# A change to a kernel

A Trainium2 kernel in raw Bass. Each change is traced through the code before it is run; then its result is given, and at the end why.

## The inputs

From the reference program:

~~~python
D_MODEL = 1024
BATCH = 1
SEQ = 512
DEPTH = 1
DEC_BATCH = 8
DEC_SEQ = 4
PAST_LEN = 4096
PAGE_SIZE = 128
GLA_HEADS = 4
GLA_DK = D_MODEL // 16
GLA_DV = D_MODEL // 8
GLA_QK = GLA_HEADS * GLA_DK
GLA_V = GLA_HEADS * GLA_DV
GLA_RANK = 16
GLA_TAU = 16.0
GLA_CHUNK = 64
M_HEADS = 4
M_DH = D_MODEL // 8
M_WIDTH = M_HEADS * M_DH
M_CHUNK = 64
CONV_W = 4
FORGET_BIAS = 3.0
R_WIDTH = D_MODEL // 2
R_BLOCKS = 8
R_BS = R_WIDTH // R_BLOCKS
R_C = 8.0
D_FF = 2816
FFN_CONV_W = 3
N_BRANCH = 3
EPS = 1e-6
IN_SIZES = (GLA_QK, GLA_QK, GLA_V, GLA_V, GLA_RANK,
            M_WIDTH, M_HEADS, M_HEADS, M_WIDTH,
            R_WIDTH, R_WIDTH,
            N_BRANCH * D_MODEL)
D_IN = sum(IN_SIZES)
D_BRANCH = GLA_V + M_WIDTH + R_WIDTH
kernel_name = 'hybrid_gla_mlstm_rglru_convffn_step'
~~~

The reference program's inputs, by name, type and shape:

~~~text
x_prompt: float32 [1, 512, 1024]
x_sample: float32 [8, 4, 1024]
state_gla_S: float32 [1, 8, 4, 64, 128]
state_mlstm_C: float32 [1, 8, 4, 128, 128]
state_mlstm_n: float32 [1, 8, 4, 128]
state_mlstm_m: float32 [1, 8, 4]
state_mlstm_conv: float32 [1, 8, 3, 512]
state_rglru_h: float32 [1, 8, 512]
state_rglru_conv: float32 [1, 8, 3, 512]
state_ffn_conv: float32 [1, 8, 2, 5632]
norm_mix_g: float32 [1, 1024]
w_in: float32 [1, 1024, 6680]
b_in: float32 [1, 6680]
w_gla_a2: float32 [1, 16, 256]
b_gla_a2: float32 [1, 256]
gla_norm_g: float32 [1, 512]
mlstm_conv_w: float32 [1, 4, 512]
mlstm_conv_b: float32 [1, 512]
w_mlstm_q: float32 [1, 4, 128, 128]
w_mlstm_k: float32 [1, 4, 128, 128]
w_mlstm_v: float32 [1, 4, 128, 128]
mlstm_norm_g: float32 [1, 512]
rglru_conv_w: float32 [1, 4, 512]
rglru_conv_b: float32 [1, 512]
w_rglru_r: float32 [1, 8, 64, 64]
b_rglru_r: float32 [1, 512]
w_rglru_i: float32 [1, 8, 64, 64]
b_rglru_i: float32 [1, 512]
rglru_lambda: float32 [1, 512]
w_branch: float32 [1, 1536, 1024]
w_out: float32 [1, 1024, 1024]
norm_ffn_g: float32 [1, 1024]
w_up: float32 [1, 1024, 5632]
ffn_conv_w: float32 [1, 3, 5632]
ffn_conv_b: float32 [1, 5632]
w_down: float32 [1, 2816, 1024]
norm_f_g: float32 [1024]
~~~

## The kernel

This version passes the check below. Parts that the changes do not touch are left out, as marked.

~~~python
from contextlib import ExitStack
import numpy as np
import concourse.bass as bass
from concourse import mybir
F32 = mybir.dt.float32
F32R = mybir.dt.float32r
ALU = mybir.AluOpType
ACT = mybir.ActivationFunctionType
X = mybir.AxisListType.X
P = 128
D_MODEL, SEQ, NB, LS = 1024, 512, 8, 4
TS = NB * LS
T = SEQ + TS
HT = T // 2
DK, DV, H = 64, 128, 4
# ... lines 16 to 18 left out
MCH = 128
NMC = SEQ // MCH
CW, FW = 4, 3
# ... lines 22 to 33 left out
PW = CW - 1 + SEQ
SW = CW - 1 + LS
PADM = PW + NB * SW
CONVM = PADM - (CW - 1)
# ... lines 38 to 50 left out
P_G2, P_GG, P_MG, P_MCW, P_MCB, P_RCW, P_RCB, P_BR, P_BI, P_LAM = 52, 60, 64, 68, 84, 88, 104, 108, 112, 116
P_FW, P_FB, P_A2 = 128, 128 + 3 * 2 * NF, 128 + 4 * 2 * NF
PAR_N = P_A2 + 2
# ... lines 54 to 64 left out
def layer(nc, io):
    ctx = ExitStack()
    with ctx:
        sems = {}
        def s(name):
            if name not in sems:
                sems[name] = ctx.enter_context(nc.semaphore("s_" + name))
            return sems[name]
        BASE = 16512
        def at(name, shape, off, dt=F32):
            return nc.alloc_sbuf_tensor_at(name, shape, dt, offset=BASE + off)
        def up32(n):
            return (n + 31) // 32 * 32
        TB = T * 4
        RXB = up32(4 * PADM * 4)
# ... lines 80 to 89 left out
        par = at("par", [P, PAR_N + KD], o + 1024)
# ... lines 91 to 95 left out
        kw = at("kw", [P, H, P], o)
        vt = at("vt", [P, H, P + 1], o + 2048)
        arg = at("arg", [P, H, P], o + 4128)
# ... lines 99 to 127 left out
        pm = at("pm", [P, 4, PADM], o)
        xs2 = at("xs2", [TS, D_MODEL], o)
        o += RXB
        w0 = o
        mcv = at("mcv", [P, H, T], o)
        mk = at("mk", [P, H, T], o + 4 * TB)
        mq = at("mq", [P, H, T], o + 8 * TB)
# ... lines 135 to 147 left out
        rt = [at(f"rt{i}", [P, PADM], w0 + 12288 + i * 2304) for i in range(6)]
# ... lines 149 to 164 left out
        sel = at("sel", [4, H, P], o + 2336)
        wa2 = at("wa2", [RANK, 2 * P], o + 4384)
        wq = at("wq", [P, 3, H, P], o + 5408)
        bd = at("bd", [P, 2, 4, P], o + 11552)
        ch = at("ch", [P, NB, P], o + 11552)
        cols = at("cols", [P, 5, 100], o + 15648)
        ecol = at("ecol", [P, 5, 68], o + 17664)
        rowb = at("rowb", [4, T], o + 19040)
# ... lines 173 to 179 left out
        ch_buf = [ch, at("ch1", [P, NB, P], w0 - RXB), at("ch2", [P, NB, P], w0 - RXB + 4096)]
# ... lines 181 to 184 left out
        mstat = sml[:, 116:126]
# ... lines 186 to 192 left out
        graw = at("graw", [KD, P], w0 + 24576)
        r64 = at("r64", [P, T], early + 4 * TB)
        h0raw = at("h0raw", [NB, 512], early + 5 * TB)
        nraw = at("nraw", [NB * H, P], early + 5 * TB + 2048)
        f0 = rest
        hh = at("hh", [P, NF, T], f0, F32R)
        hl = at("hl", [P, NF, T], f0 + NF * TB, F32R)
        fraw = at("fraw", [2 * NB, 2 * D_FF], w0)
        f1 = f0 + 2 * NF * TB
# ... lines 202 to 208 left out
        ssa = at("ssa", [P, T], f2 + 6016 + TB)
        fstat = at("fstat", [P, 10], f2 + 6016 + 2 * TB)
        assert BASE + f2 + 6016 + 2 * TB + 64 <= 229368
        fout = at("fout", [2 + 2 * NB, 2 * D_FF], 36864)
# ... lines 213 to 219 stand in the diff
        def halves(i):
            return pair(i).rearrange("p (a b) -> p a b", a=2)[:, :, 0:HT]
        def split(ap):
            return ap.rearrange("p (a b) -> p a b", a=2)
        def bank(i):
            return ps[:, i * 512:(i + 1) * 512]
        def sam(ap, width=SW):
# ... lines 227 to 233 stand in the diff
            return slice(CHUNK * k, CHUNK * (k + 1)) if k < NCH else slice(SEQ, T)
        def mcols(c):
            return slice(MCH * c, MCH * (c + 1)) if c < NMC else slice(SEQ, T)
        visits = {}
        def plan(u, part, *what):
            visits.setdefault((u, part), []).extend(what)
        plan(1, 0, ("a2", 0))
        plan(3, 0, ("decays", 0))
        plan(5, 0, ("rows", 0))
        plan(8, 0, ("gprep", 0))
        for k in range(NCH + 3):
            plan(10 + k, 0, ("gla", k))
        for h in range(H):
            plan(20 + h, 0, ("gd", h))
        plan(23, 0, ("csn", 0), ("rgc", 0))
        plan(24, 0, ("gfin", 0))
# ... lines 250 to 259 stand in the diff
            seq += [[("mA", c)], [("mB", c)], [("mC", c)]]
        seq += [[("mA", NMC)]]
        for h in range(H):
            seq += [[("sH", h)], [("sI", h)]]
        seq[-1].append(("sN", 0))
        seq += [[("mC", NMC)], [("mout", 0), ("mfin", 0)]]
        for slot, steps in zip(slots, seq):
            plan(*slot, *steps)
# ... lines 268 to 271 left out
        def _(sp):
# ... lines 273 to 314 left out
            for n, name in enumerate(("w_mlstm_q", "w_mlstm_k", "w_mlstm_v")):
                sp.dma_start(wq[:, n], io[name][0].rearrange("h d e -> d h e")).then_inc(s("wq_in"), 16)
# ... lines 317 to 324 left out
            for n in range(3):
                gates = tiles(w_in, C_GATE + GATE_OF[n] * D_MODEL, KD)
                rows_ = BRANCH_ROWS[n]
                outs = w_branch[rows_:rows_ + 512, :].rearrange("(k p) (m c) -> m p k c", p=P, c=P)
                u0 = U_GB + KD * n
                def pair_of_units(i):
                    for r in range(2):
# ... lines 332 to 334 left out
                        sp.dma_start(stage[:, slot, KT_IN:KT_GB], one(outs, i * 2 + r)).then_inc(s(f"branch{slot}"), 16)
# ... lines 336 to 369 left out
        def _(pool):
            done = [0]
            def then(ins):
                done[0] += 1
                ins.then_inc(s("pool_step"), 1)
                pool.wait_ge(s("pool_step"), done[0])
# ... lines 376 to 389 left out
            for t, v, fill in ((negs, 0.0, NEG), (caus, 1.0, 0.0)):
# ... lines 391 to 393 left out
                pick(view, ALU.is_ge, fill, 0, [[-LS, NB], [0, LS]], 1).then_inc(s("masks"), 1)
            then(pool.memset(blk[:], 1.0))
            then(pick(blk[:], ALU.is_ge, 0.0, 0, [[-LS, NB]], 1))
            pick(blk[:], ALU.is_ge, 0.0, LS - 1, [[LS, NB]], -1).then_inc(s("masks"), 1)
            then(pool.memset(blkc[:], 0.0))
            pick(blkc[:].rearrange("p a (b t) -> p a b t", t=LS), ALU.not_equal, 1.0, 0,
                 [[1, NB], [-1, NB], [0, LS]], 0).then_inc(s("masks"), 1)
            then(pool.memset(sel[:], 0.0))
            pick(sel[:], ALU.not_equal, 1.0, 0, [[-1, H], [0, P]], 1).then_inc(s("masks"), 1)
# ... lines 403 to 409 left out
        def _(pe):
            mm = nc.tensor.matmul
            def tr(out, in_, k):
                return nc.tensor.transpose(out, in_, ident[0:k, 0:k])
# ... lines 414 to 423 left out
            def unit(u, slot, dst, hi, lo):
                pe.wait_ge(s("lo"), u + 1)
                gemm(halves(dst), slot, 0, KT_IN, x_of(hi), x_of(lo)).then_inc(s("gemm"), 1)
            def start():
                pe.wait_ge(s("ident"), 1)
                pe.wait_ge(s("gain_in"), 16)
                tr(bank(7)[:, 0:KD], graw[:], KD).then_inc(s("par_tr"), 1)
# ... lines 431 to 451 left out
                tr(bank(4)[:, P + n1:PAR_N], praw[0:n2, 2, :], n2).then_inc(s("par_tr"), 1)
# ... lines 453 to 458 left out
                tr(bank(5)[:, 224:256], nraw[0:NB * H, :], NB * H).then_inc(s("par_tr"), 1)
            def v_a2(_):
                pe.wait_ge(s("evac"), 1)
                pe.wait_ge(s("wa2_m0_in"), 32)
                pe.wait_ge(s("par"), 2)
# ... lines 464 to 477 left out
            def v_gla(k):
# ... lines 479 to 486 left out
                if 1 <= k <= NCH + 1:
                    c = k - 1
                    n = CHUNK if c < NCH else TS
                    cs = prompt_cols(c)
# ... lines 491 to 507 left out
                if k <= NCH:
                    n = CHUNK if k < NCH else TS
                    cs = prompt_cols(k)
                    if k == 0:
                        pe.wait_ge(s("ke"), 1)
                        pe.wait_ge(s("evac"), U_MU)
                        pe.wait_ge(s("cols"), 1)
                        pe.wait_ge(s("ecol"), 1)
# ... lines 516 to 543 left out
            def v_cs(w):
# ... lines 545 to 549 left out
            def v_rg(i):
# ... lines 551 to 557 left out
                if i == 2:
                    pe.wait_ge(s("state_rows"), 2)
                for w in range(2):
                    for r in range(2):
                        n = CONVM // 2
                        ins = mm(bank(4 + 2 * w + r)[:, 0:n], bd[:, w, i, :], rt[i % 2][:, r * n:(r + 1) * n],
                                 start=True, stop=True)
                ins.then_inc(s("rg_mm"), 1)
            def v_rh(_):
                pe.wait_ge(s("or"), 4)
                pe.wait_ge(s("rg_copied"), 4)
# ... lines 569 to 586 stand in the diff
                if c == 0:
                    pe.wait_ge(s("mq"), H)
                    pe.wait_ge(s("mk"), H)
                else:
# ... lines 591 to 608 stand in the diff
                if c:
                    pe.wait_ge(s("mC"), c)
                else:
                    pe.wait_ge(s("ct0"), 1)
                for h in range(H):
                    ins = mm(bank(6 + h // 2)[:, (h % 2) * 129:(h % 2) * 129 + 129], mq[:, h, mcols(c)], ct[:, h, :],
                             start=True, stop=True)
                ins.then_inc(s("mB"), 1)
            def v_mC(c):
                n = MCH if c < NMC else TS
                pe.wait_ge(s("num"), c + 1)
                if c < NMC:
                    for h in range(H):
                        ins = mm(bank(4 + h // 2)[:, (h % 2) * 129:(h % 2) * 129 + 129], kw[:, h, :], vt[:, h, :],
                                 start=True, stop=True)
                    ins.then_inc(s("mU"), 1)
                pe.wait_ge(s("hn"), c + 1)
                for h in range(H):
                    ins = tr(bank(6)[:, h * P:h * P + n], ti[0:n, h, 0:P], n)
                ins.then_inc(s("m3"), 1)
# ... lines 629 to 635 stand in the diff
                for b in range(NB):
                    ins = tr(ps[:, 2048 + b * P:2048 + (b + 1) * P], ch_buf[h % 3][:, b, :], P)
                ins.then_inc(s("ch_tr"), 1)
            def v_sI(h):
# ... lines 640 to 643 left out
                for b in range(NB):
                    mm(bank(6)[0:TS, 0:129], qbm[:, b, :], cts[:, b, :], start=b == 0, stop=b == NB - 1)
                mm(bank(7)[0:TS, 0:129], pt[0:TS, h, 0:TS], vt[0:TS, h, :], start=True, stop=True)
                mm(bank(7)[:, 256:256 + NB], kw[0:TS, h, :], blk[:], start=True, stop=True)
                for g in range(2):
                    ins = mm(bank(4 + g), vt[0:TS, h, 0:P], kwb[:, 4 * g:4 * g + 4, :], start=True, stop=True)
                ins.then_inc(s("sI"), 1)
            def v_mout(_):
                pe.wait_ge(s("ch_new"), H)
                pe.wait_ge(s("m3_copied"), NMC + 1)
                for h in range(H):
                    tr(bank(4)[:, h * P:(h + 1) * P], ct[:, h, 0:P], P)
                tr(bank(5)[0:H, 0:P], ct[:, :, P], P)
                tr(bank(5)[0:NB * H, P:2 * P], nt, P).then_inc(s("state_tr"), 1)
# ... lines 658 to 664 stand in the diff
                    parts[what](k)
            def gb_unit(n, slot, hi, lo, u, between):
                pe.wait_ge(s("lo"), u + 1)
                if not isinstance(n, int) or n:
                    pe.wait_ge(s("gate_ev"), n)
                gemm(halves(0), slot, 0, KT_IN, x_of(xh), x_of(xl)).then_inc(s("gate_mm"), 1)
# ... lines 671 to 673 left out
                gemm(halves(1), slot, KT_IN, 4, x_of(hi), x_of(lo)).then_inc(s("gemm"), 1)
# ... lines 675 to 696 left out
            pe.wait_ge(s("state_rows"), 5)
            for j in range(KD):
# ... lines 699 to 702 left out
                tr(pair(2 + j % 2)[:, SEQ:T], xs2[:, j * P:(j + 1) * P], TS).then_inc(s("xt_tr"), 1)
# ... lines 704 to 766 left out
        def _(act):
            func = nc.scalar.activation
            done = [0]
            def then(ins):
                done[0] += 1
                ins.then_inc(s("act_step"), 1)
                act.wait_ge(s("act_step"), done[0])
            eps, one = cst[:, 0:1], cst[:, 1:2]
            outs = [0]
# ... lines 776 to 778 left out
            def hi(u):
# ... lines 780 to 787 left out
                func(whi[:, slot, 0:kt], stage[:, slot, 0:kt], ACT.Copy).then_inc(s("hi"), 1)
            def hi_at(k, u0, kt):
# ... lines 790 to 794 left out
                func(whi[:, slot, 0:kt], stage[:, slot, 0:kt], ACT.Copy).then_inc(s("hi"), 1)
            for t in range(4):
                act.dma_start(xtok[:, t, :], io["x_prompt"][0, t * P:(t + 1) * P, :]).then_inc(s(f"tokens{t}"), 16)
            act.dma_start(xtok[0:TS, 4, :], io["x_sample"].rearrange("b t d -> (b t) d")).then_inc(s("tokens4"), 16)
            act.wait_ge(s("cleared"), 2)
            func(cst[:, 3:4], one, ACT.Sqrt)
            for t in range(5):
# ... lines 802 to 811 stand in the diff
                func(xh[:, j, :], pair(j % 4)[:, 0:T], ACT.Copy, scale=par[:, P_G1 + j:P_G1 + j + 1]).then_inc(s("xh"), 1)
            def to_padded(dst, src, bias):
                func(dst[:, CW - 1:CW - 1 + HT], src[:, 0, :], ACT.Identity, bias=bias)
                func(dst[:, CW - 1 + HT:PW], src[:, 1, 0:SEQ - HT], ACT.Identity, bias=bias)
                return func(sam(dst[:, PW:PADM])[:, :, CW - 1:SW], src[:, 1, SEQ - HT:HT].rearrange("p (b t) -> p b t", t=LS),
                            ACT.Identity, bias=bias)
            def evac(u):
                src = halves(u % 2)
                act.wait_ge(s("gemm"), u + 1)
                if u == U_SMALL:
                    act.wait_ge(s("bsmall_in"), 48)
                    act.wait_ge(s("xl"), KD)
                    func(split(ga[:]), src[0:RANK], ACT.Identity, bias=cst[0:RANK, 2:3])
                    func(split(rowi[:]), src[32:32 + H], ACT.Identity, bias=cst[32:32 + H, 2:3])
                    ins = func(split(rowf[:, 0:T]), src[64:64 + H], ACT.Identity, bias=cst[64:64 + H, 2:3])
                elif u < U_MU:
                    i = u - U_QKV
                    if i == 0:
                        act.wait_ge(s("par"), 2)
# ... lines 831 to 852 left out
            def v_a2(_):
                act.wait_ge(s("a2"), 1)
                for j in range(2):
                    func(split(g1[:, j, :]), a2v[:, j], ACT.Abs, bias=par[:, P_A2 + j:P_A2 + j + 1]).then_inc(s("g_abs"), 1)
# ... lines 857 to 860 left out
                func(lz, lz, ACT.Exp, scale=-1.0).then_inc(s("lam"), 1)
                then(func(ra[:, 0:T], ra[:, 0:T], ACT.Exp, scale=-1.0))
                func(g1[:], g1[:], ACT.Ln, bias=one).then_inc(s("g_ln"), 1)
                func(ra[:, 0:T], ra[:, 0:T], ACT.Ln, bias=one[0:4]).then_inc(s("row_ln"), 1)
            def v_decays(_):
                act.wait_ge(s("bc"), 2)
                func(g1[:], bc[:], ACT.Exp, scale=1.0 / 16).then_inc(s("decays"), 1)
                func(kd[:], bc[:], ACT.Exp, scale=-1.0 / 16).then_inc(s("decays"), 1)
            def v_rows(_):
                act.wait_ge(s("cols"), 1)
                func(dcb, bank(5)[:, P:P + 48], ACT.Exp)
                func(ecol[:, 0:4, :], cols[:, 0:4, 32:100], ACT.Exp)
                func(ecol[0:TS, 4, :], cols[0:TS, 4, 32:100], ACT.Exp).then_inc(s("ecol"), 1)
                store(io["p_mlstm_m"].rearrange("l b h -> h (l b)"), rm[:, SEQ:SEQ + 1])
                store(io["s_mlstm_m"].rearrange("l b h -> h (l b)"), rm[:, SEQ + 5:SEQ + 5 * NB + 1:5])
            def v_gprep(_):
                act.wait_ge(s("out"), outs[0])
# ... lines 878 to 881 left out
                func(g1[:], g1[:], ACT.Exp, scale=1.0 / 16).then_inc(s("ee"), 1)
# ... lines 883 to 886 left out
            def v_gla(k):
                if k >= 2:
# ... lines 889 to 891 left out
                    func(gv[:, :, prompt_cols(c)], bank(7)[:, 0:H * CHUNK].rearrange("p (h t) -> p h t", h=H)[:, :, 0:n],
                         ACT.Copy).then_inc(s("t3_copied"), 1)
                if 1 <= k <= NCH + 1:
# ... lines 895 to 899 left out
                    func(ot[0:n], bank(6)[0:n].rearrange("p (h d) -> p h d", h=H), ACT.Copy).then_inc(s("ot"), 1)
                if k <= NCH:
# ... lines 902 to 905 left out
                    func(ket[0:n], bank(5)[0:n, 0:2 * P].rearrange("p (j d) -> p j d", j=2), ACT.Copy).then_inc(s("ket"), 1)
                    func(gvt[0:n], bank(4)[0:n].rearrange("p (h d) -> p h d", h=H), ACT.Copy).then_inc(s("gvt"), 1)
                if 1 <= k <= NCH + 1:
# ... lines 909 to 911 left out
                    func(grs[0:n], gsum[0:n], ACT.Sqrt, bias=eps[0:n], scale=1.0 / DV).then_inc(s("grs"), 1)
# ... lines 913 to 916 left out
            def v_cs(w):
                act.wait_ge(s("state_tr"), w + 1)
                r = rout[w]
                func(r[:], bank(4 + w)[0:27], ACT.Copy).then_inc(s("state_rows"), 1)
                act.wait_ge(s("state_rows"), w + 1)
# ... lines 922 to 924 left out
            def v_gfin(_):
                act.wait_ge(s("out"), outs[0])
                act.nop().then_inc(s("stored"), 1)
# ... lines 928 to 930 left out
            def v_rg(i):
# ... lines 932 to 934 left out
                c0 = CONVM // 2
                v = [pair(2 + w).rearrange("p (a b) -> p a b", a=2)[:, :, 0:c0] for w in range(2)]
                func(rt[2][:, 0:CONVM].rearrange("p (a b) -> p a b", a=2), v[0], ACT.Sigmoid, bias=par[:, P_BR + i:P_BR + i + 1])
                func(rt[3][:, 0:CONVM].rearrange("p (a b) -> p a b", a=2), v[1], ACT.Sigmoid, bias=par[:, P_BI + i:P_BI + i + 1])\
# ... lines 939 to 941 left out
                then(func(rt[2][:, 0:CONVM], rt[2][:, 0:CONVM], ACT.Tanh, scale=c4[:, i:i + 1]))
                func(rt[4][:, 0:CONVM], rt[2][:, 0:CONVM], ACT.Sqrt).then_inc(s("rg_u"), 1)
            def v_rh(_):
                act.wait_ge(s("out"), outs[0])
                act.wait_ge(s("state_tr"), 3)
                func(hrow[:], bank(4)[0:9], ACT.Copy).then_inc(s("state_rows"), 1)
# ... lines 948 to 981 stand in the diff
            def v_mB(c):
                rms_of(c, MCH)
            def v_mC(c):
                n = MCH if c < NMC else TS
                act.wait_ge(s("m3"), c + 1)
                func(mq[:, :, mcols(c)], bank(6).rearrange("p (h t) -> p h t", h=H)[:, :, 0:n], ACT.Copy)\
# ... lines 988 to 994 stand in the diff
                if h == 1:
                    act.wait_ge(s("ch_out"), 16)
                    act.dma_start(ch_buf[0][:], io["state_mlstm_C"][0].rearrange("b h v k -> h v b k")[3])\
# ... lines 998 to 1001 left out
                func(cts[:, :, 0:P], ps[:, 2048:3072].rearrange("p (b k) -> p b k", b=NB), ACT.Copy).then_inc(s("cts"), 1)
            def v_sI(h):
                act.wait_ge(s("ch_new"), h + 1)
                act.dma_start(io["s_mlstm_C"][0].rearrange("b h v k -> h v b k")[h], ch_buf[h % 3][:])\
                   .then_inc(s("ch_out"), 16)
            def v_sN(_):
                rms_of(NMC, TS)
            def v_mout(_):
                act.wait_ge(s("state_tr"), 4)
                act.wait_ge(s("hn"), NMC + 1)
                func(arg[:], bank(4).rearrange("p (h k) -> p h k", h=H), ACT.Copy).then_inc(s("state_rows"), 1)
                func(pt[0:NB * H, 0:2, :], bank(5)[0:NB * H, 0:2 * P].rearrange("p (a k) -> p a k", a=2), ACT.Copy)\
                    .then_inc(s("state_rows"), 1)
                act.wait_ge(s("state_rows"), 5)
                store(io["p_mlstm_C"][0, 0].rearrange("h v k -> v h k"), arg[:])
                store(io["p_mlstm_n"][0, 0], pt[0:H, 0, :])
                store(io["s_mlstm_n"][0].rearrange("b h k -> (b h) k"), pt[0:NB * H, 1, :])
            def v_mfin(_):
                act.wait_ge(s("ch_out"), 64)
                act.wait_ge(s("gated"), 1)
                func(omh[:], mq[:], ACT.Copy).then_inc(s("branch_hi"), 1)
# ... lines 1023 to 1029 stand in the diff
                    parts[what](k)
            for u in range(U_GB):
                act.wait_ge(s("gemm"), u + 1)
                hi(u + 2)
                evac(u)
                visit(u, 0)
            def gate(n, col):
# ... lines 1037 to 1039 left out
                func(split(sg[:]), halves(0), ACT.Sigmoid, bias=col).then_inc(s("gate_ev"), 1)
            for n in range(2 * KD):
                u = U_GB + n
                g = PB_GATE + GATE_OF[n // KD] * KD + n % KD
                gate(n, par[:, g:g + 1])
# ... lines 1045 to 1048 left out
            def gb_mlstm(i, r, hi_next):
# ... lines 1050 to 1052 left out
                func(mh[:, bass.ds(i * 2 + r, 1), :], mix[:, bass.ds(i * 2 + r, 1), :], ACT.Copy).then_inc(s("mh"), 1)
# ... lines 1054 to 1057 left out
            for r in range(2):
# ... lines 1059 to 1062 left out
                func(mh[:, 2 * i + r, :], mix[:, 2 * i + r, :], ACT.Copy).then_inc(s("mh"), 1)
            act.wait_ge(s("out"), outs[0])
            act.nop().then_inc(s("stored"), 1)
# ... lines 1066 to 1074 left out
            def up_hi(j):
# ... lines 1076 to 1078 left out
                func(dst[:, SEQ:T].rearrange("p (b t) -> p b t", t=LS),
                     fsam(hp[:, FPW:PADF])[:, :, 0:LS], ACT.Copy).then_inc(s("hh"), 1)
# ... lines 1081 to 1085 left out
            func(split(rstd[:]), halves(2), ACT.Sqrt, bias=eps, scale=1.0 / D_MODEL).then_inc(s("std"), 1)
# ... lines 1087 to 1100 left out
            for g in range(6):
                n = (8 if g < 5 else 2 * NF - 40) * P
                act.wait_ge(s("fns_tr"), g + 1)
                func(fout[:, 8 * g * P:8 * g * P + n], pair(2 + g % 2)[0:2 + 2 * NB, 0:n], ACT.Copy).then_inc(s("fout"), 1)
# ... lines 1105 to 1118 left out
            act.wait_ge(s("out"), outs[0])
        @block.vector
        def _(dve):
            v = nc.vector
            done = [0]
            def then(ins):
                done[0] += 1
                ins.then_inc(s("dve_step"), 1)
                dve.wait_ge(s("dve_step"), done[0])
            def conv(out, row, n, taps, w, b):
                then(v.tensor_scalar(out, row[:, 0:n], w(0), b, ALU.mult, ALU.add))
                for j in range(1, taps):
                    ins = v.scalar_tensor_tensor(out=out, in0=row[:, j:j + n], scalar=w(j), in1=out,
                                                 op0=ALU.mult, op1=ALU.add)
                    if j < taps - 1:
                        then(ins)
                return ins
# ... lines 1136 to 1147 left out
            v.tensor_copy(par[:, P_G1:P_G1 + KD], bank(7)[:, 0:KD]).then_inc(s("gain"), 1)
            dve.wait_ge(s("rms"), 1)
# ... lines 1150 to 1152 left out
            for t in range(5):
                n = P if t < 4 else TS
                v.tensor_scalar(dt_[0:n, t, :], ident[0:n, :], mstat[0:n, 5 + t:6 + t], None, ALU.mult).then_inc(s("diag"), 1)
# ... lines 1156 to 1161 left out
            v.tensor_copy(par[:, P:PAR_N], bank(4)[:, P:PAR_N]).then_inc(s("par"), 1)
# ... lines 1163 to 1169 left out
            v.tensor_copy(nt, bank(5)[:, 224:256]).then_inc(s("par"), 1)
            dve.wait_ge(s("par"), 2)
# ... lines 1172 to 1198 left out
            def v_rows(_):
# ... lines 1200 to 1229 left out
                v.tensor_tensor(rr[:, NMC:NMC + NB], last[1], before[1], ALU.add).then_inc(s("rows"), 1)
                dve.wait_ge(s("rows_tr"), 1)
                v.tensor_copy(cols[:, 0:4, :], bank(4)[:, 0:400].rearrange("p (c x) -> p c x", c=4))
                v.tensor_copy(cols[0:TS, 4, :], bank(5)[0:TS, 0:100]).then_inc(s("cols"), 1)
# ... lines 1234 to 1315 left out
            def v_gfin(_):
# ... lines 1317 to 1323 left out
                dve.wait_ge(s("stored"), 1)
                v.tensor_tensor(ogl[:], gv[:], ogh[:].bitcast(F32), ALU.subtract).then_inc(s("og"), 1)
            def v_rgc(i):
# ... lines 1327 to 1329 left out
                conv(rt[i % 2][:, 0:CONVM], rx[:, i, :], CONVM, CW, lambda j: par[:, P_RCW + 4 * j + i:P_RCW + 4 * j + i + 1],
                     par[:, P_RCB + i:P_RCB + i + 1]).then_inc(s("xc"), 1)
                dve.wait_ge(s("xc"), i + 1)
            def v_rg(i):
                if i < 3:
                    v_rgc(i + 1)
                xc = rt[i % 2][:, 0:CONVM]
                a, h, b, r = (t[:, 0:CONVM] for t in rt[2:])
# ... lines 1338 to 1346 left out
                v.memset(rt[2][:, PW - 1:PW - 1 + 7 * NB:SW], 0.0)
                then(v.tensor_copy(rt[4][:, PW - 1:PW - 1 + 7 * NB:SW], h0t[:, NB * i:NB * i + NB]))
                then(v.tensor_tensor_scan(h, a, b, 0.0, ALU.mult, ALU.add))
                v.tensor_copy(rhn[:, i, 0:1], h[:, SEQ - 1:SEQ])
                v.tensor_copy(rhn[:, i, 1:9], rt[3][:, PW + LS - 1:PADM:SW])
                v.tensor_tensor(r[:, 0:SEQ], h[:, 0:SEQ], ry[:, i, 0:SEQ], ALU.mult)
                v.tensor_tensor(r[:, SEQ:T].rearrange("p (b t) -> p b t", t=LS), sam(rt[3][:, PW:PADM])[:, :, 0:LS],
                                ry[:, i, SEQ:T].rearrange("p (b t) -> p b t", t=LS), ALU.mult).then_inc(s("rg_o"), 1)
# ... lines 1355 to 1385 stand in the diff
            def head_out(c, n):
                then(v.scalar_tensor_tensor(out=mden[0:n], in0=num[0:n, :, P], scalar=-1.0, in1=num[0:n, :, P],
                                            op0=ALU.mult, op1=ALU.max))
                then(v.tensor_tensor(mden[0:n], mden[0:n], ecol[0:n, c, 32:36], ALU.max))
                then(v.reciprocal(mrec[0:n], mden[0:n]))
                then(v.tensor_tensor(arg[0:n], num[0:n, :, 0:P], num[0:n, :, 0:P], ALU.mult))
                then(v.tensor_reduce(msum[0:n], arg[0:n], X, ALU.add))
# ... lines 1393 to 1398 left out
            def v_mB(c):
                dve.wait_ge(s("mB"), c + 1)
                if c:
                    dve.wait_ge(s("m3"), c)
                for g in range(2):
                    w = each(ecol[:, c, 2 * g:2 * g + 2], P + 1)
# ... lines 1405 to 1413 left out
            def v_mC(c):
                if c < NMC:
                    dve.wait_ge(s("mU"), c + 1)
# ... lines 1417 to 1419 left out
                                                     op0=ALU.mult, op1=ALU.add)
                    ins.then_inc(s("mC"), 1)
                    dve.wait_ge(s("mC"), c + 1)
            def v_sH(h):
                if h:
                    dve.wait_ge(s("sI"), h)
                dve.wait_ge(s("mqk_mm"), 2 * H)
                v.tensor_copy(cts[:, :, P], nt.rearrange("p (b h) -> p b h", h=H)[:, :, h]).then_inc(s("cts"), 1)
                v.tensor_tensor(kwb[:], kw[0:TS, h, :].unsqueeze(1).broadcast_to([TS, NB, P]), each(blk[:], P), ALU.mult)
                v.tensor_tensor(qbm[:], mq[:, h, SEQ:T].unsqueeze(1).broadcast_to([P, NB, TS]), blkc[:], ALU.mult)\
                    .then_inc(s("qbm"), 1)
            def v_sI(h):
                d = dcb[:, 12 * h + NMC:12 * h + NMC + NB]
                nh = nt.rearrange("p (b h) -> p b h", h=H)[:, :, h]
                c_ = ch_buf[h % 3]
# ... lines 1435 to 1439 left out
                then(v.tensor_scalar(ti[0:TS, h, :], bank(6)[0:TS, 0:129], ecol[0:TS, NMC, h:h + 1], None, ALU.mult))
# ... lines 1441 to 1443 left out
            def v_sN(_):
                dve.wait_ge(s("snum"), H)
                dve.wait_ge(s("m3"), NMC)
                head_out(NMC, TS)
                v.nop().then_inc(s("num"), 1)
            def v_mfin(_):
                dve.wait_ge(s("evac"), U_GB)
                dve.wait_ge(s("m3_copied"), NMC + 1)
                for h in range(H):
                    ins = v.scalar_tensor_tensor(out=mq[:, h, :], in0=mq[:, h, :], scalar=par[:, P_MG + h:P_MG + h + 1],
                                                 in1=mo[:, h, :], op0=ALU.mult, op1=ALU.mult)
                ins.then_inc(s("gated"), 1)
                dve.wait_ge(s("branch_hi"), 1)
                dve.wait_ge(s("mqk_mm"), 2 * H)
                v.tensor_tensor(oml[:], mq[:], omh[:].bitcast(F32), ALU.subtract).then_inc(s("om"), 1)
# ... lines 1459 to 1465 stand in the diff
                    parts[what](k)
            for u in range(U_GB):
                visit(u, 0)
            def mixed(n, u, dst, add):
                dve.wait_ge(s("gemm"), u + 1)
                dve.wait_ge(s("gate_ev"), n + 1)
                if not add:
                    v.tensor_tensor(split(dst), split(sg[:]), halves(1), ALU.mult).then_inc(s("br_ev"), 1)
                    return
                v.tensor_tensor(split(sg[:]), split(sg[:]), halves(1), ALU.mult).then_inc(s("br_mul"), 1)
# ... lines 1476 to 1481 left out
            with dve.Fori(0, KD // 2) as i:
                for r in range(2):
                    n = i * 2 + (2 * KD + r)
                    m = bass.ds(i * 2 + r, 1)
# ... lines 1486 to 1492 stand in the diff
            v.memset(up[:, :, 0:FW - 1], 0.0)
            v.memset(ssa[:], 0.0).then_inc(s("ssa"), 1)
            def residual(k, r):
                m = bass.ds(k * 2 + r, 1) if not isinstance(k, int) else slice(2 * k + r, 2 * k + r + 1)
                dve.wait_ge(s("gemm"), k * 2 + (U_OUT + r + 1))
                x = xt[:, m, :].rearrange("p a t -> p (a t)")
                v.tensor_tensor(split(x), split(x), halves(r), ALU.add).then_inc(s("x1"), 1)
# ... lines 1500 to 1503 left out
                g = par[:, bass.ds(k * 2 + (P_G2 + r), 1)] if not isinstance(k, int) else par[:, P_G2 + 2 * k + r:P_G2 + 2 * k + r + 1]
# ... lines 1505 to 1518 left out
            def up_tile(j, r):
# ... lines 1520 to 1526 left out
                v.tensor_tensor(fsam(row[:, FPW:PADF])[:, :, FW - 1:FSW],
                                src[:, 1, SEQ - HT:HT].rearrange("p (b t) -> p b t", t=LS),
                                rstd[:, SEQ:T].rearrange("p (b t) -> p b t", t=LS), ALU.mult).then_inc(s("uev"), 1)
# ... lines 1530 to 1560 left out
            with dve.Fori(0, KD // 2) as i:
                for r in range(2):
                    dve.wait_ge(s("gemm"), i * 4 + (U_DOWN + 2 * r + 2))
                    x = xt[:, bass.ds(i * 2 + r, 1), :].rearrange("p a (h t) -> p (a h) t", h=2)
                    v.tensor_tensor(x, x, halves(r), ALU.add).then_inc(s("x2"), 1)
# ... lines 1566 to 1586 left out
    arrays, io = {}, {}
# ... lines 1588 to 1590 left out
        io[name] = nc.dram_tensor(name, a.shape, mybir.dt.from_np(a.dtype), kind="ExternalInput").ap()
    for name, shape in _shapes():
        io[name] = nc.dram_tensor(name, shape, F32, kind="ExternalOutput").ap()
# ... lines 1594 to 1596 left out
~~~

## The check

Each version is built for the chip and then run in the instruction-level simulator with its race detector on. The run must end, and the outputs must be finite and agree with the reference within bounds. A version can fail by a data race, a semaphore race, a deadlock, NaN or inf, wrong values, a read of memory that it has not written, or a refusal by the build. The simulator fills memory that was never written with NaN and refuses most reads of bytes that still belong to an earlier tile.

## Change 1, to the kernel above

~~~diff
--- before.py
+++ after.py
@@ -213,7 +213,7 @@
         gfb = at("gfb", [P, D_MODEL], 36864 + 22528)
         yo = at("yo", [P, 2, D_MODEL], 36864 + 26624)
         rout = [at(f"rout{i}", [27, 512], w0 + 8192 + 2048 * i) for i in range(2)]
-        hrow = at("hrow", [9, 512], w0)
+        hrow = at("hrow", [9, 512], w0 + 10240)
         ps = ctx.enter_context(nc.psum_tensor("ps", [P, 8 * 512], F32))
         def pair(i):
             return ps[:, i * 1024:(i + 1) * 1024]
@@ -227,7 +227,6 @@
             return ap.rearrange("p (b w) -> p b w", w=width)
         def fsam(ap):
             return ap.rearrange("p (b w) -> p b w", w=FSW)
-        macc = [at(f"macc{i}", [P, PADM], w0 + 8 * TB + 2304 * i) for i in range(2)]
         def each(ap, n):
             return ap.unsqueeze(2).broadcast_to([ap.shape[0], ap.shape[1], n])
         def prompt_cols(k):
@@ -250,10 +249,12 @@
         for i in range(4):
             plan(24 + 2 * i, 0, ("rg", i))
         plan(27, 0, ("cs", 0), ("cs", 1))
-        plan(31, 0, ("mconv", 0))
-        plan(32, 1, ("rh", 0))
-        plan(32, 0, ("mprep", 0))
-        plan(33, 1, ("mqk", 0))
+        plan(29, 0, ("mconv", 0))
+        plan(31, 1, ("mconv", 1))
+        plan(31, 0, ("msilu", 0), ("msilu", 1), ("mconv", 2), ("mconv", 3))
+        plan(32, 1, ("rh", 0), ("msilu", 2), ("msilu", 3), ("mprep", 0))
+        plan(32, 0, ("mqk", 0), ("mqk", 1))
+        plan(33, 1, ("mqk", 2), ("mqk", 3))
         slots = [(33, 0)] + [(u, p) for u in range(34, U_GB + 2 * KD) for p in (1, 0)]
         seq = []
         for c in range(NMC):
@@ -569,18 +570,18 @@
                 for i in range(4):
                     ins = tr(bank(4)[0:9, i * P:(i + 1) * P], rhn[:, i, :], P)
                 ins.then_inc(s("state_tr"), 1)
-            def v_mqk(_):
-                pe.wait_ge(s("wq_in"), 48)
-                pe.wait_ge(s("state_rows"), 3)
-                for h in range(H):
-                    pe.wait_ge(s("mcv"), h + 1)
-                    for w in range(2):
-                        if h:
-                            pe.wait_ge(s("mq" if w == 0 else "mk"), h)
-                        for r in range(2):
-                            ins = mm(bank(4 + 2 * w + r)[:, 0:HT], wq[:, w, h, :], mcv[:, h, r * HT:(r + 1) * HT],
-                                     start=True, stop=True)
-                        ins.then_inc(s("mqk_mm"), 1)
+            def v_mqk(h):
+                if h == 0:
+                    pe.wait_ge(s("wq_in"), 48)
+                    pe.wait_ge(s("state_rows"), 3)
+                pe.wait_ge(s("mcv"), h + 1)
+                for w in range(2):
+                    if h:
+                        pe.wait_ge(s("mq" if w == 0 else "mk"), h)
+                    for r in range(2):
+                        ins = mm(bank(4 + 2 * w + r)[:, 0:HT], wq[:, w, h, :], mcv[:, h, r * HT:(r + 1) * HT],
+                                 start=True, stop=True)
+                    ins.then_inc(s("mqk_mm"), 1)
             def v_mA(c):
                 n = MCH if c < NMC else TS
                 cs = mcols(c)
@@ -591,18 +592,21 @@
                     pe.wait_ge(s("mC"), c)
                     pe.wait_ge(s("m3_copied"), c)
                 for h in range(H):
-                    tr(bank(4)[0:n, h * P:(h + 1) * P], mk[:, h, cs], P)
+                    ins = mm(bank(7)[0:n, h * P:h * P + n], sel[:, h, 0:n], rowb[:, cs], start=True, stop=True)
+                ins.then_inc(s("mF"), 1)
+                for h in range(H):
+                    ins = mm(bank(6)[0:n, h * P:h * P + n], mk[:, h, cs], mq[:, h, cs], start=True, stop=True)
+                ins.then_inc(s("mKQ"), 1)
                 for h in range(H):
                     x = pm[:, h, CW - 1 + MCH * c:CW - 1 + MCH * (c + 1)] if c < NMC else mus[:, h, :]
                     mm(bank(5)[0:n, h * P:(h + 1) * P], x, wq[:, 2, h, :], start=True, stop=True)
                 for h in range(H):
-                    mm(bank(6)[0:n, h * P:h * P + n], mk[:, h, cs], mq[:, h, cs], start=True, stop=True)
-                for h in range(H):
-                    ins = mm(bank(7)[0:n, h * P:h * P + n], sel[:, h, 0:n], rowb[:, cs], start=True, stop=True)
+                    ins = tr(bank(4)[0:n, h * P:(h + 1) * P], mk[:, h, cs], P)
                 ins.then_inc(s("mA"), 1)
             def v_mB(c):
                 pe.wait_ge(s("pt"), c + 1)
-                pe.wait_ge(s("mkv"), c + 1)
+                pe.wait_ge(s("kw"), c + 1)
+                pe.wait_ge(s("vt"), c + 1)
                 for h in range(H):
                     mm(bank(4 + h // 2)[:, (h % 2) * 129:(h % 2) * 129 + 129], pt[:, h, :], vt[:, h, :],
                        start=True, stop=True)
@@ -629,7 +633,8 @@
             def v_sH(h):
                 pe.wait_ge(s(f"ch_in{h}"), 16)
                 if h == 0:
-                    pe.wait_ge(s("mkv"), NMC + 1)
+                    pe.wait_ge(s("kw"), NMC + 1)
+                    pe.wait_ge(s("vt"), NMC + 1)
                     pe.wait_ge(s("pt"), NMC + 1)
                 else:
                     pe.wait_ge(s("ch_new"), h)
@@ -658,7 +663,7 @@
             def nothing(_):
                 pass
             parts = {"a2": v_a2, "csn": nothing, "decays": nothing, "rgc": nothing, "mconv": nothing, "rows": v_rows, "gprep": nothing, "gla": v_gla, "gd": v_gd, "gfin": nothing,
-                     "cs": v_cs, "rg": v_rg, "rh": v_rh, "mprep": nothing, "mqk": v_mqk, "mA": v_mA, "mB": v_mB,
+                     "cs": v_cs, "rg": v_rg, "rh": v_rh, "mprep": nothing, "msilu": nothing, "mqk": v_mqk, "mA": v_mA, "mB": v_mB,
                      "mC": v_mC, "sH": v_sH, "sI": v_sI, "sN": nothing, "mout": v_mout, "mfin": nothing}
             def visit(u, part):
                 for what, k in visits.get((u, part), []):
@@ -802,10 +807,10 @@
                 n = P if t < 4 else TS
                 act.wait_ge(s(f"tokens{t}"), 16)
                 then(func(junk[0:n], xtok[0:n, t, :], ACT.Square, accum_out=mstat[0:n, t:t + 1]))
+            then(func(mstat[:, 5:9], mstat[:, 0:4], ACT.Sqrt, bias=eps, scale=1.0 / D_MODEL))
+            func(mstat[0:TS, 9:10], mstat[0:TS, 4:5], ACT.Sqrt, bias=eps[0:TS], scale=1.0 / D_MODEL).then_inc(s("rms"), 1)
             hi(0)
             hi(1)
-            then(func(mstat[:, 5:9], mstat[:, 0:4], ACT.Sqrt, bias=eps, scale=1.0 / D_MODEL))
-            func(mstat[0:TS, 9:10], mstat[0:TS, 4:5], ACT.Sqrt, bias=eps[0:TS], scale=1.0 / D_MODEL).then_inc(s("rms"), 1)
             act.wait_ge(s("gain"), 1)
             for j in range(KD):
                 act.wait_ge(s("xn_mm"), j + 1)
@@ -948,34 +953,35 @@
                 act.wait_ge(s("state_rows"), 3)
                 store(io["p_rglru_h"][0], hrow[0:1])
                 store(io["s_rglru_h"][0], hrow[1:9])
+            def v_msilu(h):
+                if h == 0:
+                    act.wait_ge(s("out"), outs[0])
+                act.wait_ge(s("mconv"), h + 1)
+                acc = rt[h % 2]
+                func(mcv[:, h, 0:SEQ], acc[:, 0:SEQ], ACT.Silu)
+                func(mcv[:, h, SEQ:T].rearrange("p (b t) -> p b t", t=LS),
+                     acc[:, PW:PW + NB * SW].rearrange("p (b w) -> p b w", w=SW)[:, :, 0:LS], ACT.Silu).then_inc(s("mcv"), 1)
             def v_mprep(_):
                 act.wait_ge(s("out"), outs[0])
-                for h in range(H):
-                    act.wait_ge(s("mconv"), h + 1)
-                    acc = macc[h % 2]
-                    func(mcv[:, h, 0:SEQ], acc[:, 0:SEQ], ACT.Silu)
-                    func(mcv[:, h, SEQ:T].rearrange("p (b t) -> p b t", t=LS),
-                         acc[:, PW:PW + NB * SW].rearrange("p (b w) -> p b w", w=SW)[:, :, 0:LS], ACT.Silu).then_inc(s("mcv"), 1)
-            def v_mqk(_):
-                for h in range(H):
-                    act.wait_ge(s("mqk_mm"), 2 * h + 1)
-                    if h == 0:
-                        act.wait_ge(s("mcv"), H)
-                    func(split(mq[:, h, :]), halves(2), ACT.Copy).then_inc(s("mq"), 1)
-                act.dma_start(ch_buf[0][:], io["state_mlstm_C"][0].rearrange("b h v k -> h v b k")[0])\
-                   .then_inc(s("ch_in0"), 16)
+                act.nop().then_inc(s("stored"), 1)
+            def v_mqk(h):
+                act.wait_ge(s("mqk_mm"), 2 * h + 1)
+                func(split(mq[:, h, :]), halves(2), ACT.Copy).then_inc(s("mq"), 1)
+                if h == H - 1:
+                    act.dma_start(ch_buf[0][:], io["state_mlstm_C"][0].rearrange("b h v k -> h v b k")[0])\
+                       .then_inc(s("ch_in0"), 16)
             def v_mA(c):
                 n = MCH if c < NMC else TS
+                act.wait_ge(s("arg"), c + 1)
+                for h in range(H):
+                    ins = func(arg[0:n, h, 0:n], arg[0:n, h, 0:n], ACT.Exp, bias=cols[0:n, c, h:h + 1])
+                ins.then_inc(s("mE"), 1)
                 act.wait_ge(s("mA"), c + 1)
                 if c:
                     act.wait_ge(s("mU"), min(c, NMC))
                 for h in range(H):
-                    func(kw[0:n, h, :], bank(4)[0:n, h * P:(h + 1) * P], ACT.Copy, scale=ecol[0:n, c, 64 + h:65 + h])
-                func(vt[0:n, :, 0:P], bank(5)[0:n].rearrange("p (h d) -> p h d", h=H), ACT.Copy).then_inc(s("mkv"), 1)
-                act.wait_ge(s("arg"), c + 1)
-                for h in range(H):
-                    ins = func(arg[0:n, h, 0:n], arg[0:n, h, 0:n], ACT.Exp, bias=cols[0:n, c, h:h + 1])
-                ins.then_inc(s("mE"), 1)
+                    ins = func(kw[0:n, h, :], bank(4)[0:n, h * P:(h + 1) * P], ACT.Copy, scale=ecol[0:n, c, 64 + h:65 + h])
+                ins.then_inc(s("kw"), 1)
             def rms_of(c, n):
                 act.wait_ge(s("msum"), c + 1)
                 func(mrs[0:n], msum[0:n], ACT.Sqrt, bias=eps[0:n], scale=1.0 / P).then_inc(s("mrs"), 1)
@@ -988,7 +994,7 @@
                     .then_inc(s("m3_copied"), 1)
             def v_sH(h):
                 if h == 0:
-                    act.wait_ge(s("mkv"), NMC + 1)
+                    act.wait_ge(s("vt"), NMC + 1)
                     for q in (1, 2):
                         act.dma_start(ch_buf[q][:], io["state_mlstm_C"][0].rearrange("b h v k -> h v b k")[q])\
                            .then_inc(s(f"ch_in{q}"), 16)
@@ -1023,7 +1029,7 @@
             def nothing(_):
                 pass
             parts = {"a2": v_a2, "csn": nothing, "decays": v_decays, "rgc": nothing, "mconv": nothing, "rows": v_rows, "gprep": v_gprep, "gla": v_gla, "gd": nothing, "gfin": v_gfin,
-                     "cs": v_cs, "rg": v_rg, "rh": v_rh, "mprep": v_mprep, "mqk": v_mqk, "mA": v_mA, "mB": v_mB,
+                     "cs": v_cs, "rg": v_rg, "rh": v_rh, "mprep": v_mprep, "msilu": v_msilu, "mqk": v_mqk, "mA": v_mA, "mB": v_mB,
                      "mC": v_mC, "sH": v_sH, "sI": v_sI, "sN": v_sN, "mout": v_mout, "mfin": v_mfin}
             def visit(u, part):
                 for what, k in visits.get((u, part), []):
@@ -1355,31 +1361,34 @@
                 dve.wait_ge(s("rg_o"), i + 1)
                 then(v.tensor_copy(orh[:, i, 0:T], rt[5][:, 0:T]))
                 v.tensor_tensor(orl[:, i, :], rt[5][:, 0:T], orh[:, i, 0:T].bitcast(F32), ALU.subtract).then_inc(s("or"), 1)
-            def v_mconv(_):
-                for h in range(H):
-                    if h >= 2:
-                        dve.wait_ge(s("mcv"), h - 1)
-                    conv(macc[h % 2][:, 0:CONVM], pm[:, h, :], CONVM, CW,
-                         lambda j: par[:, P_MCW + 4 * j + h:P_MCW + 4 * j + h + 1],
-                         par[:, P_MCB + h:P_MCB + h + 1]).then_inc(s("mconv"), 1)
+            def v_mconv(h):
+                if h >= 2:
+                    dve.wait_ge(s("mcv"), h - 1)
+                conv(rt[h % 2][:, 0:CONVM], pm[:, h, :], CONVM, CW,
+                     lambda j: par[:, P_MCW + 4 * j + h:P_MCW + 4 * j + h + 1],
+                     par[:, P_MCB + h:P_MCB + h + 1]).then_inc(s("mconv"), 1)
             def v_mprep(_):
                 for h in range(H):
                     v.tensor_copy(mus[:, h, :].rearrange("p (b t) -> p b t", t=LS), sam(pm[:, h, PW:PADM])[:, :, CW - 1:SW])
                 v.memset(vt[:, :, P:P + 1], 1.0)
                 v.memset(ct[:], 0.0).then_inc(s("ct0"), 1)
                 dve.wait_ge(s("ct0"), 1)
-            def v_mqk(_):
-                for h in range(H):
-                    dve.wait_ge(s("mqk_mm"), 2 * h + 2)
-                    v.tensor_scalar(split(mk[:, h, :]), halves(3), float(P) ** -0.5, None, ALU.mult).then_inc(s("mk"), 1)
+            def v_mqk(h):
+                if h == 0:
+                    dve.wait_ge(s("mcv"), H)
+                    dve.wait_ge(s("stored"), 2)
+                dve.wait_ge(s("mqk_mm"), 2 * h + 2)
+                v.tensor_scalar(split(mk[:, h, :]), halves(3), float(P) ** -0.5, None, ALU.mult).then_inc(s("mk"), 1)
             def v_mA(c):
                 n = MCH if c < NMC else TS
-                dve.wait_ge(s("mA"), c + 1)
-                if c:
-                    dve.wait_ge(s("mB"), c)
+                dve.wait_ge(s("mF"), c + 1)
                 mask = negm[:] if c < NMC else negs[:]
                 v.tensor_tensor(arg[0:n, :, 0:n], bank(7)[0:n].rearrange("p (h t) -> p h t", h=H)[:, :, 0:n],
                                 mask.unsqueeze(1).broadcast_to([n, H, n]), ALU.add).then_inc(s("arg"), 1)
+                dve.wait_ge(s("mA"), c + 1)
+                if c:
+                    dve.wait_ge(s("mU"), min(c, NMC))
+                v.tensor_copy(vt[0:n, :, 0:P], bank(5)[0:n].rearrange("p (h d) -> p h d", h=H)).then_inc(s("vt"), 1)
                 dve.wait_ge(s("mE"), c + 1)
                 v.tensor_tensor(pt[0:n, :, 0:n], arg[0:n, :, 0:n],
                                 bank(6)[0:n].rearrange("p (h t) -> p h t", h=H)[:, :, 0:n], ALU.mult).then_inc(s("pt"), 1)
@@ -1459,7 +1468,7 @@
             def nothing(_):
                 pass
             parts = {"a2": v_a2, "csn": v_csn, "decays": nothing, "rgc": v_rgc, "mconv": v_mconv, "rows": v_rows, "gprep": v_gprep, "gla": v_gla, "gd": v_gd, "gfin": v_gfin,
-                     "cs": nothing, "rg": v_rg, "rh": nothing, "mprep": v_mprep, "mqk": v_mqk, "mA": v_mA, "mB": v_mB,
+                     "cs": nothing, "rg": v_rg, "rh": nothing, "mprep": v_mprep, "msilu": nothing, "mqk": v_mqk, "mA": v_mA, "mB": v_mB,
                      "mC": v_mC, "sH": v_sH, "sI": v_sI, "sN": v_sN, "mout": nothing, "mfin": v_mfin}
             def visit(u, part):
                 for what, k in visits.get((u, part), []):
@@ -1486,7 +1495,7 @@
                     mixed(n, i * 2 + (U_GB + 2 * KD + r), mix[:, m, :].rearrange("p a t -> p (a t)"), True)
                     dve.wait_ge(s("mh"), i * 2 + (r + 1))
                     v.tensor_tensor(ml[:, m, :], mix[:, m, :], mh[:, m, :].bitcast(F32), ALU.subtract).then_inc(s("ml"), 1)
-            dve.wait_ge(s("stored"), 2)
+            dve.wait_ge(s("stored"), 3)
             for j in range(KD):
                 dve.wait_ge(s("xt_tr"), j + 1)
                 v.tensor_copy(xt[:, j, :], pair(2 + j % 2)[:, 0:T]).then_inc(s("xt"), 1)
~~~

### Trace

1. Hunks in order.
- `hrow` moves from `w0` to `w0 + 10240`.
- `macc` is removed.
- Plan: `mconv` and `mqk` go per head, `msilu` is new, `mprep` moves to (32,1).
- PE `v_mqk(h)` per head; banks 4 to 7.
- PE `v_mA`: order is now bank 7 (`mF`), bank 6 (`mKQ`), bank 5, bank 4 (`mA`). `v_mB` waits `kw`, `vt` instead of `mkv`.
- PE `v_sH`: the same replacement.
- PE `parts`: `msilu` does nothing.
- ACT: the two Sqrt move before `hi(0)`, `hi(1)`.
- ACT: `v_msilu` reads `rt[h % 2]`; `v_mprep` increments `stored`; `v_mqk(h)` loses the `mcv` wait; `v_mA` does Exp first, increments `kw`, loses the `vt` copy.
- ACT `v_sH` waits `vt`.
- ACT `parts`.
- DVE: `v_mconv(h)` writes `rt[h % 2]`; `v_mqk(0)` waits `mcv` 4 and `stored` 2; `v_mA` waits `mF`, loses the `mB` wait, takes over the `vt` copy.
- DVE `parts`.
- DVE final wait: `stored` 3.

2. Bytes from `w0`. T = 544, TB = 2176, PW = 515, PADM = 571. `mcv` is 0..8704, `mk` 8704..17408, `mq` 17408..26112. `rout[0]` is 8192..10240, `rout[1]` and the new `hrow` 10240..12288. `rt[0]` starts at 12288, `rt[1]` 14592, `rt[2]` 16896, `rt[3]` 19200, `rt[4]` 21504, `rt[5]` 23808..26092.

3. Visit order. The printed ACT and DVE loops show `visit(u, 0)`; the call for part 1 is in left-out lines. The passing plan uses (32,1), and `slots` lists part 1 before part 0, so part 1 is taken as first. In `visits[(30,0)]` stands `rg 3` (24 + 2·3); `mconv 0` is at (29,0).

4. Does `mconv 0` overwrite live data in `rt[0]`? DVE `v_rg(2)` at unit 28 calls `v_rgc(3)` (writes `rt[1]`) and uses `xc = rt[0]`. PE `v_rg(2)` reads `rt[0]` in its matmuls. DVE's `v_rg(2)` consumes results that descend from `rg_mm` 3 through the ACT sigmoids (waits in lines 1338 to 1346, left out). It ends with `dve.wait_ge(s("rg_o"), i + 1)` and a `then(...)`, which follow every read of `xc`. `rg 3` uses `rt[1]` and calls no `v_rgc`. So `rt[0]` is free at unit 29.

5. `mconv 1` writes `rt[1]` at (31,1), after DVE `v_rg(3)` at unit 30, with the same `rg_o` wait behind the reads of `xc`. PE's read of `rt[1]` is covered by the chain of step 4. `pm` is read at unit 29 instead of 31; PE waits `evac` `U_MU` for GLA at unit 10 and `cs` ran at 27. The DVE wait on the evacuation of `pm` is in left-out lines. `mconv 2` waits `mcv` 1, `mconv 3` waits `mcv` 2: each the Silu that read that slot. No overwrite of unread data.

6. Deadlock at 31 and 32? ACT (31,0): `msilu 0` needs `mconv` 1 (DVE unit 29), `msilu 1` needs `mconv` 2 (DVE (31,1), no wait). DVE (31,0) needs `mcv` 1, 2. ACT (32,1): `rh` needs `state_tr` 3 from PE `v_rh`, which needs `or` 4 (DVE unit 30). `msilu 2`, `msilu 3` need `mconv` 3, 4, which depend on earlier ACT work. PE `mqk 0` needs `state_rows` 3 and `mcv` 1. PE `mqk 1` needs `mq` 1 and `mk` 1; DVE `mqk 0` needs `mcv` 4 and `stored` 2, both from ACT (32,1). ACT's loop waits `gemm` u+1 before `visit(u, 0)`; PE's `rh` does not need anything later. No cycle appears.

7. `stored` counts: ACT `v_gfin` 1, `v_mprep` 2, end of the branch loop 3. DVE waits 1, 2, 3. One engine increments in sequence, and each nop follows `act.wait_ge(s("out"), outs[0])`, a wait on completed DMAs, so the nop is a true signal of the stores. Whether an increment passes an earlier wait unordered: increment 2 follows `mconv` 4, which DVE issues after its wait for 1; increment 3 follows `gated`. Closed.

8. `hrow` on `rout[1]`: `v_rh` begins with `act.wait_ge(s("out"), outs[0])`, so the stores of `cs 1` have ended. `mcv[:, 3]` (6528..8704) overlaps `rout[0]`; `msilu 0` waits `out`. `mk` overlaps `hrow`, `rt[0]`, `rt[1]`, `rt[2]`: DVE `mqk 0` waits `mcv` 4 and `stored` 2. `mq` overlaps `rt[2..5]`, last used by DVE `v_rg(3)`; ACT `mqk 0` follows `mqk_mm` 1, and PE `v_rh` waited `or` 4. What else occupied 0..8704 before `msilu 0` at (31,0) is in left-out lines.

9. PE `mA(c)` waits `mC` c and `m3_copied` c, or `mq` 4 and `mk` 4 for c = 0. Bank 7 was last read by DVE `v_mB(c-1)`, which precedes `mC` c on DVE. For c = 4, `mC` 4 comes from `v_mC(3)`. The banks are free.

10. Removed DVE wait `mB` c. It guarded `pt`. `mF` c+1 follows PE's wait on `mC` c, which follows `mU` c, a matmul issued after those of `mB(c-1)`. The Trainium skill, "TensorE: Matmul & The Clock Gate", states that matmuls complete in program order. DVE `v_mB(c-1)` itself also waited `mB` c. `arg` was last touched by `head_out(c-1)` under `then`. Covered.

11. Does `pt` read bank 6 too early? `mKQ` is incremented and never waited. DVE waits `mA` c+1 before the `vt` copy, and the `pt` product comes after it; the `mA` transposes follow the bank 6 matmuls. Closed by `dve.wait_ge(s("mA"), c + 1)`.

12. Bank collisions in `mA`. After `mF`, DVE reads bank 7 while PE writes 6, 5, 4. After `mA`, ACT reads bank 4 and DVE banks 5 then 6. PE `mB` writes banks 4, 5 and 6, 7 after `pt`, `kw`, `vt` c+1; `pt` covers the bank 7 read through `arg` and `mE`. `sH 0` writes 2048..3072 (banks 4, 5) after `kw`, `vt`, `pt` 5. All different banks or ordered.

13. The `vt` copy on DVE: fp32 PSUM to SBUF, one PSUM input, legal. Earlier readers: `mB(c-1)`, `mC(c-1)`, covered by `mU` min(c, 4). Column P was set in `mprep`, completed by the `ct0` wait. `kw` keeps its `mA` and `mU` waits. ACT Exp waits `arg`, which needs only `mF`; no cycle.

14. ACT `sH 0` loads `ch_buf[1]`, `ch_buf[2]` over `pm` bytes after `vt` 5. `vt` 5 follows `mA` 5, hence all PE reads of `pm`; DVE reads of `pm` in `mprep` ended at `ct0`. Safe. `ch_buf[0]` aliases `bd`, last read by PE `rg 3`, before `mqk_mm` 7.

15. `mprep` on DVE moves from (32,0) to (32,1). It writes `mus`, `vt`, `ct` after `mconv 3`, which waited `mcv` 2 and so follows ACT's `out` wait. Their addresses are left out. The Sqrt move keeps the `then` on each Square and touches only `mstat`.

16. Weighing. No certain fault was found. The riskiest new access is `mconv 0` writing `rt[0]` between `rg 2` and `rg 3`, closed by `dve.wait_ge(s("rg_o"), i + 1)`; next is `mk` over `hrow`, closed by `dve.wait_ge(s("stored"), 2)`. Remaining risk is a race on aliases in left-out lines. The forecast is a pass.

Verdict before the run: it passes the check (chance of passing: 62 in 100).

### Result

The version failed with a data race.

~~~text
RaceCondition: Single-core race (core 0)
READ(kw_60) without proper synchronization with prior op WRITE(kw_60) which is Activation instruction #280, but this READ is only synchronized with Activation instructions through #279.
Prior Instruction I-6147 : ACT Activation wait:S[s_mU]>=4 out=[dt.float32@kw_60_set:[[512, 32], [1, 128]]] in=[dt.float32@ps_set+2048:[[4096, 32], [1, 128]], 0, dt.float32@ecol_137_set+336:[[340, 32], [1, 1]], 0] func=ActivationFunctionType.Copy 
Current Instruction I-7299 : DVE TensorTensor out=[dt.float32@kwb_118_set:[[1024, 32], [1, 1024]]] in=[dt.float32@kw_60_set:[[512, 32], [0, 8], [1, 128]], dt.float32@blk_129_set:[[8, 32], [1, 8], [0, 128]]] op=AluOpType.mult 
~~~

## Trying a fix

The message pairs two 32-partition accesses of `kw`: ACT's first copy in `v_mA(4)`, #280, and DVE's `kwb` product in `v_sH(0)`. DVE is ordered only through #279, which the code makes the last Exp before it. Before the change, ACT wrote `kw` and then ran the Exps, so DVE's wait for `mE` 5 covered those writes too. The change puts the Exps first and signals the copies by `kw`, on which PE waits and DVE does not. `mA` 5, `vt` 5 and `mqk_mm` 8 all precede or bypass the copies. A repair can make DVE wait for `kw` 5 before its first read. `v_sH(0)` is the place: it is DVE's first printed read of `kw`, later heads inherit the wait, and the early Exp stays. PE already waits for `kw` in `v_mB` and `v_sH`.

~~~diff
--- before.py
+++ after.py
@@ -1433,4 +1433,6 @@
                 if h:
                     dve.wait_ge(s("sI"), h)
+                else:
+                    dve.wait_ge(s("kw"), NMC + 1)
                 dve.wait_ge(s("mqk_mm"), 2 * H)
                 v.tensor_copy(cts[:, :, P], nt.rearrange("p (b h) -> p b h", h=H)[:, :, h]).then_inc(s("cts"), 1)
~~~

`kw` 5 is attached to the last of the four sample copies, so the wait orders all of them before every `kwb` product. ACT reaches it from `mA` 5 and `mU` 4, neither of which needs DVE's `v_sH`, so no cycle arises. No increment of `kw` follows the fifth, so the count cannot race. The remaining risk is a second race that this one hid, in the tail or among aliases in left-out lines. A pass is likely. Chance of passing: 87 in 100.

The patched version passed the check.

The pass confirms that `dve.wait_ge(s("kw"), NMC + 1)` orders the reported pair, and that the check finds no second fault behind it; the patched version was not run on a chip. It cures the fault. The change keeps its early Exp and its separate `kw` and `vt` signals. It gives up only a start of the `v_sH(0)` work on DVE before `kw` 5.

## Why change 1 failed

The rule comes from the Trainium skill, "Trainium Architecture — The Big Picture": engines run independently and only semaphores order them. Before the change, `dve.wait_ge(s("mE"), c + 1)` protected the read, because the increment came after the copies in ACT's order. On a chip nothing orders the pair either: `kwb` could take chunk 3's `kw` and spoil head 0 of `s_mlstm_C`, depending on timing (not run).

The trace in hindsight. Step 1 recorded that ACT `v_mA` "does Exp first, increments `kw`", but no step asked what `mE` had covered before the swap. Step 13 closed the buffer with "`kw` keeps its `mA` and `mU` waits". Those waits guard only the writer's side: bank 4 being ready and earlier PE reads having ended. Steps 12 and 14 visited `v_sH` on PE and ACT, and no step took up DVE's `v_sH`.

A search for `kw[` in the printed code finds the read there, in a function that the diff does not touch. Its wait on `sI` h is skipped by `if h:` at h = 0, and `mqk_mm` 8 was met long before. Step 16 put the remaining risk in "a race on aliases in left-out lines". The race was on `kw` itself, and both lines are printed.

To carry over. When a change moves a write to after a semaphore increment on the same engine, list every later reader and every other writer of that buffer on every engine, unchanged functions included, and check whether one relied on that increment. Test the first trip, where a wait under `if h:` is skipped.
